# A change to a kernel

A Trainium2 kernel in raw Bass. Each change is traced through the code before it is run; then its result is given, and at the end why.

## The inputs

From the reference program:

~~~python
D_MODEL = 1024
BATCH = 1
SEQ = 128
DEPTH = 1
DEC_BATCH = 1
DEC_SEQ = 256
PAST_LEN = 128
GRID_W = 64
D_MIX = D_MODEL
D_RNN = D_MIX // 2
D_FOURIER = D_MIX - D_RNN
RNN_HEADS = 8
RNN_HEAD_DIM = D_RNN // RNN_HEADS
CONV_W = 4
CONV_LEFT = 2
RG_C = 8.0
FOURIER_GROUPS = 4
FOURIER_GROUP_DIM = D_FOURIER // FOURIER_GROUPS
D_IN = 2 * D_RNN + D_FOURIER
N_GROUPS = 4
EXPERTS_PER_GROUP = 4
N_EXPERTS = N_GROUPS * EXPERTS_PER_GROUP
TOP_K = 2
D_EXPERT = D_MODEL // 2
ALPHA = (2.0 * DEPTH) ** 0.25
BETA = (8.0 * DEPTH) ** -0.25
LN_EPS = 1e-5
N_MOD = 6
kernel_name = "hybrid_rglru_fnet_hmoe_flow_step"
~~~

The reference program's inputs, by name, type and shape:

~~~text
x_prompt: float32 [1, 128, 1024]
x_sample: float32 [1, 256, 1024]
state_rglru: float32 [1, 1, 2, 512]
c: float32 [1, 1024]
c_ctx: float32 [1024]
ln_in_g: float32 [1024]
ln_in_b: float32 [1024]
w_ada: float32 [1, 1024, 6144]
b_ada: float32 [1, 6144]
w_in: float32 [1, 1024, 1536]
conv_w: float32 [1, 4, 512]
conv_b: float32 [1, 512]
rg_wa: float32 [1, 2, 8, 64, 64]
rg_ba: float32 [1, 2, 512]
rg_wi: float32 [1, 2, 8, 64, 64]
rg_bi: float32 [1, 2, 512]
rg_lam: float32 [1, 2, 512]
fn_w: float32 [1, 4, 128, 128]
fn_b: float32 [1, 512]
w_out: float32 [1, 1024, 1024]
ln1_g: float32 [1, 1024]
ln1_b: float32 [1, 1024]
router_g_w: float32 [1, 1024, 4]
router_g_b: float32 [1, 4]
router_e_w: float32 [1, 1024, 16]
router_e_b: float32 [1, 16]
ex_w_gate: float32 [1, 16, 1024, 512]
ex_w_up: float32 [1, 16, 1024, 512]
ex_w_down: float32 [1, 16, 512, 1024]
ln2_g: float32 [1, 1024]
ln2_b: float32 [1, 1024]
~~~

## The kernel

This version passes the check below. Parts that the changes do not touch are left out, as marked.

~~~python
from contextlib import ExitStack
import numpy as np
import concourse.bass as bass
from concourse import mybir
F32 = mybir.dt.float32
F32R = mybir.dt.float32r
BF16 = mybir.dt.bfloat16
I32 = mybir.dt.int32
ALU = mybir.AluOpType
ACT = mybir.ActivationFunctionType
AX = mybir.AxisListType
P = 128
D = 1024
KD = D // P
SEQ = 128
LAT = 256
TOK = SEQ + LAT
NT = TOK // P
DR = D // 2
CR = DR // P
FG = 4
NE = 16
NG = 4
EPG = NE // NG
FE = D // 2
KF = FE // P
# ... lines 27 to 29 left out
W = SEQ + 3 + LAT + 1
# ... lines 31 to 33 left out
XW = W + 3
UNIT = 4096
RING = 6
# ... lines 37 to 44 stand in the diff
NU = 3 * NE
LAST = NE - 1
G2_AT = NE - 3
C_ID = 0
C_COD16 = 128
# ... lines 50 to 56 stand in the diff
F_TRI = F_LAT + 2 * 512
NDFT = F_TRI + 2 * P
# ... lines 59 to 61 left out
def constants():
    c = np.zeros((P, NCONST), np.float32)
    c[:, C_ID:C_ID + P] = np.eye(P)
    c[:, C_IOTA:C_IOTA + NSLOT] = np.arange(NSLOT)
# ... lines 66 to 73 stand in the diff
    def dft(n):
        a = 2 * np.pi * (np.outer(np.arange(n), np.arange(n)) % n) / n
        return np.cos(a) / np.sqrt(n), np.sin(a) / np.sqrt(n)
# ... lines 77 to 92 left out
def build(nc, t):
    ctx = ExitStack()
    with ctx:
        def sem(name):
            return ctx.enter_context(nc.semaphore(name))
        def at(name, off, shape, dt=F32):
            return nc.alloc_sbuf_tensor_at(name, shape, dt, offset=off)
        base = (nc._sbuf_addr_for_side("left") + 31) // 32 * 32
        RB = UNIT * 4
# ... lines 102 to 105 left out
        place = [o]
        def keep(name, shape, dt=F32):
            n = int(np.prod(shape[1:])) * (2 if dt == BF16 else 4)
            n = (n + 31) // 32 * 32
            place[0] += n
            return at(name, place[0] - n, shape, dt)
        cst = keep("cst", [P, NCONST])
        tri_ones = keep("tri_ones", [P, 2, P], BF16)
# ... lines 114 to 119 stand in the diff
        cond32 = keep("cond32", [P, KD, 32])
# ... lines 121 to 126 stand in the diff
        pw = keep("pw", [P, 2, NT])
        wk = keep("wk", [P, 2, NT])
# ... lines 129 to 151 stand in the diff
        Prow = at("Prow", A0 + 9216, [P, 2, TOK])
        selA = at("selA", A0 + 26624, [P, 2, HS])
        xTa = at("xTa", A0 + 12288, [P, KD // 2, XCOL])
        xTb = at("xTb", rows0, [P, KD // 2, XCOL])
        assert 12288 + KD // 2 * XCOL * 4 <= 26624 and KD // 2 * XCOL * 4 <= 16384
        xs = [at("xs0", A0 + 26624, [P, KD, CAP]), at("xs1", A0 + 30720, [P, KD, CAP])]
        sg = at("sg", A0 + 34816, [P, FE])
        hid = at("hid", A0 + 36864, [P, FE])
        hTs = at("hTs", A0 + 38912, [P, KF, CAP])
        selT = [at("selT0", A0 + 40960, [P, TOK], F32R), at("selT1", A0 + 70016, [P, TOK], F32R)]
# ... lines 162 to 169 stand in the diff
        ln2 = at("ln2", rows0 + 6 * D * 4, [P, 2, D])
        hT = at("hT", B0, [P, KD, W])
# ... lines 172 to 179 stand in the diff
        dft = at("dft", o, [P, NDFT]); o += NDFT * 4
        fnw = at("fnw", o, [P, FG, P]); o += FG * P * 4
        hfb = at("hfb", o, [P, 2, W]); o += 2 * W * 4
# ... lines 183 to 196 left out
        PS = ctx.enter_context(nc.psum_tensor("PS", [P, 8, 512], F32))
        s = {n: sem(n) for n in (
            "const_in iota_in rowA_in rowB_in lnin_in wbd_in smallw_in ln1_in ln2_in rtr_in cols_ps "
            "cols_sb cond_done zeroed ln_xhat xT_ps xT_sb mrow_sb modT_ps mod_sb h_done win_ps win_sb "
            "conv_done gate_ps gate_act rec_v mult_done q_done ta_done sq_done scan_done gelu_t gelu_th "
            "gelu_done yr_done z_ps z_sb f_ps f_sb yf_ps yf_sb row_ps row_sb mix_ps x1n "
# ... lines 203 to 209 stand in the diff
            "out_done var_done root_done").split()}
        pos_in = [sem(f"pos_in{i}") for i in range(NT - 1)]
# ... lines 212 to 215 left out
        def need(eng, name, value):
            if isinstance(value, int) and value <= 0:
                return
            eng.wait_ge(s[name], value)
        def p1_loaded(eng, u):
            slot = (u + 1) % RING
            eng.wait_ge(ring_in[slot], 16 * ((u + 1) // RING + (slot > 0)))
# ... lines 223 to 252 left out
        def loaded(eng, v):
            eng.wait_ge(ring_in[v % SLOTS], 16 * (ring_base[v % SLOTS] + v // SLOTS + 1))
# ... lines 255 to 258 left out
        def tokens_of(eng, e):
            return eng.value_load(cnt[0:1, 1 + e:2 + e], min_val=0, max_val=TOK)
        def fork(eng, n, few, many):
            with eng.If(n > HALF):
                many()
            with eng.Else():
                few()
# ... lines 266 to 284 stand in the diff
                tokens = t["x_prompt"][0] if i == 0 else t["x_sample"][0, (i - 1) * P:i * P]
                sp.dma_start(xn[:, i, :], tokens).then_inc(x_in[i], 16)
                if i > 0:
                    sp.dma_start(pos[:, i - 1, :], t["pos"][(i - 1) * P:i * P]).then_inc(pos_in[i - 1], 16)
            for u, (src, c0) in enumerate(p1_units):
                if u >= RING:
                    sp.wait_ge(s["p1_used"], used_before.get(u, u + 1 - RING))
                sp.dma_start(unit3(ring[(u + 1) % RING]), src[:, :, c0:c0 + 512]).then_inc(ring_in[(u + 1) % RING], 16)
# ... lines 293 to 300 left out
                if u == 12:
                    sp.dma_start(cst[:, C_IOTA:], t["const"][:, C_IOTA:]).then_inc(s["iota_in"], 16)
            for v, e, j in order:
# ... lines 304 to 307 left out
                else:
                    sp.wait_ge(s["unit_used"], v - SLOTS + 1)
                sp.dma_start(weights(v, D if j == 2 else 512), experts[j][:, e]).then_inc(ring_in[v % SLOTS], 16)
            sp.wait_ge(s["unit_used"], NU - SLOTS + 1)
# ... lines 312 to 314 left out
            most = most_of(sp)
            def again(k, pb, e):
                sp.wait_ge(s["ov_acc"], k * NT + 1)
                for j in range(3):
                    sp.dma_start(unit3(ring[j], D if j == 2 else 512),
                                 experts[j][:, bass.ds(e, 1)].rearrange("p a k n -> p (a k) n")).then_inc(s["ov_in"], 16)
            overflow(sp, most, again)
            for i in range(NT):
                sp.wait_ge(s["fin_done"], i + 1)
                dst = t["y_prompt"][0] if i == 0 else t["y_sample"][0, (i - 1) * P:i * P]
                sp.dma_start(dst, y12[:, i, :]).then_inc(s["out_done"], 16)
            sp.wait_ge(s["out_done"], 16 * NT)
        @block.scalar
        def _(act):
            n_step = [0]
# ... lines 330 to 333 left out
            def link(ins):
                n_step[0] += 1
                ins.then_inc(s["act_step"], 1)
                act.wait_ge(s["act_step"], n_step[0])
            act.dma_start(rowA[0:NA, :], t["colsA"]).then_inc(s["rowA_in"], 16)
            act.dma_start(cst[:, 0:C_IOTA], t["const"][:, 0:C_IOTA]).then_inc(s["const_in"], 16)
            act.dma_start(rowB[0:NB, :], t["colsB"]).then_inc(s["rowB_in"], 16)
            act.wait_ge(s["cols_sb"], 1)
            for q, c0 in enumerate((A_CTX, A_C)):
                act.activation(cond[:, :, q], cols[:, c0:c0 + KD], ACT.Exp, scale=-1.0).then_inc(s["cond_done"], 1)
# ... lines 344 to 393 left out
            for w in range(12):
# ... lines 395 to 401 left out
                src = PS[:, w % 4, 0:W]
# ... lines 403 to 410 left out
                if w >= 8:
# ... lines 412 to 415 left out
                    act.copy(Z[:, c % 2, 2, :], PS[:, 7, 0:256]).then_inc(s["z_sb"], 1)
# ... lines 417 to 420 left out
            act.copy(tri_ones[:, :, :], dft[:, F_TRI:].rearrange("p (a n) -> p a n", n=P)).then_inc(s["tri_done"], 1)
            for n in range(4, 10):
                ada_rows(n)
            act.wait_ge(s["yr_done"], CR)
            for r in range(6):
                act.wait_ge(s["row_ps"], r + 1)
                act.copy(rows[:, r, :], PS[:, 6:8, :].rearrange("p a n -> p (a n)")).then_inc(s["row_sb"], 1)
# ... lines 428 to 436 left out
            def h2_high(i):
# ... lines 438 to 440 left out
                act.copy(h2H[:, i, :], tts[i]).then_inc(s["h2hi"], 1)
# ... lines 442 to 454 left out
            def x_out(n):
                h, k = n // KD, n % KD
                act.wait_ge(s["disp_ps"], n + 1)
                dst = (xTa if k < KD // 2 else xTb)[:, k % (KD // 2), h * HS:(h + 1) * HS]
                act.copy(dst, PS[:, 4 + n % 4, 0:HS]).then_inc(s["disp_sb"], 1)
# ... lines 460 to 466 left out
            act.copy(Prow[:, :, :], PS[:, 2:4, 0:TOK]).then_inc(s["prow_sb"], 1)
            for n in range(KD, 2 * KD):
# ... lines 469 to 475 stand in the diff
                    act.wait_ge(s["disp_sb"], 2 * KD)
                    act.wait_ge(s["sel_done"], 2 * NT)
# ... lines 478 to 497 stand in the diff
                    used(act, unit(e - 1, 2))
# ... lines 499 to 519 stand in the diff
                    used(act, unit(NE - 2, 0))
                act.wait_ge(s["g2_ps"], n + 1)
                act.copy(g2r[:, n // 2, (n % 2) * 512:(n % 2 + 1) * 512], PS[:, 7, :]).then_inc(s["g2_sb"], 1)
# ... lines 523 to 537 left out
            most = most_of(act)
            def again(k, pb, e):
                off = act.value_load(cnt[0:1, bass.ds(pb * NE + e + 1 + NE, 1)], min_val=0, max_val=NSLOT)
                act.wait_ge(s["ov_acc"], k * NT + 1)
                act.copy(xs[0][:, 0:KD // 2, :], xTa[:, :, bass.ds(off, CAP)])
                act.copy(xs[0][:, KD // 2:, :], xTb[:, :, bass.ds(off, CAP)]).then_inc(s["ov_xs"], 1)
                act.wait_ge(s["ov_g"], k + 1)
                act.activation(sg[:, :], PS[:, 0, :], ACT.Tanh, scale=0.5).then_inc(s["ov_sg"], 1)
                act.wait_ge(s["ov_ht"], k + 1)
                act.copy(hTs[:, :, :], PS[:, 2, :].rearrange("p (c n) -> p c n", n=P)).then_inc(s["ov_hts"], 1)
                act.wait_ge(s["ov_y"], k + 1)
                act.copy(yh[:, :], PS[:, 3:5, :].rearrange("p a n -> p (a n)")).then_inc(s["ov_yh"], 1)
# ... lines 550 to 553 left out
        def _(dve):
            n_step = [0]
            n_norm = [0]
            def step(ins):
                n_step[0] += 1
                ins.then_inc(s["dve_step"], 1)
            def link(ins):
                step(ins)
                dve.wait_ge(s["dve_step"], n_step[0])
# ... lines 563 to 615 left out
            def modulate(hf):
# ... lines 617 to 629 left out
                for k in range(k0, k0 + 4):
                    for q, (c0, n) in enumerate(SEG):
                        last = dve.tensor_scalar(hT[:, k, c0:c0 + n], hT[:, k, c0:c0 + n], cmod[:, 0, k, q:q + 1],
# ... lines 633 to 773 left out
            dve.tensor_tensor(rs[:, 4, :], rs[:, 2, :], rs[:, 1, :], ALU.subtract).then_inc(s["assign_done"], 1)
            link(dve.tensor_tensor_scan(rt[:, 3].rearrange("p i e -> p (i e)"), cst[:, C_SEG:C_SEG + NT * NE],
                                        rt[:, 4].rearrange("p i e -> p (i e)"), 0.0, ALU.mult, ALU.add))
            dve.tensor_tensor(before16[:, :, :], rt[:, 3], rt[:, 4], ALU.subtract).then_inc(s["assign_done"], 1)
# ... lines 778 to 783 left out
            dve.wait_ge(s["dve_step"], n_step[0] - 1)
            step(dve.tensor_reduce(pw[:, 0, :], rt[:, 3], AX.X, ALU.add))
            step(dve.tensor_reduce(pw[:, 1, :], rt[:, 4], AX.X, ALU.add))
            dve.wait_ge(s["dve_step"], n_step[0])
            dve.nop().then_inc(s["pw_done"], 1)
            def pick(m):
                h, i = m // NT, m % NT
                need(dve, "sel_done", m - 1)
                dve.tensor_scalar(selA[:, m % 2, :], cst[:, C_IOTA + h * HS:C_IOTA + (h + 1) * HS], pw[:, 0, i:i + 1],
                                  None, ALU.is_equal).then_inc(s["selA_done"], 1)
# ... lines 794 to 808 left out
            tot, off = totoff[:, 0, :], totoff[:, 1, :]
            link(dve.tensor_reduce(small[:, 0:1], tot, AX.X, ALU.max))
# ... lines 811 to 818 stand in the diff
                row = cst[:, C_ROW + q:C_ROW + q + 1]
                link(dve.tensor_scalar(io[:, q, :], off, row, 1.0, ALU.add, ALU.add))
# ... lines 821 to 826 stand in the diff
            link(dve.tensor_tensor(rs[:, 6, :], rs[:, 6, :], rs[:, 7, :], ALU.mult))
            link(dve.reciprocal(wk[:, 0, :], rs[:, 6, :]))
            link(dve.tensor_tensor(wk[:, 1, :], wk[:, 0, :], rs[:, 5, :], ALU.mult))
            step(dve.tensor_tensor(rt[:, 3], oh1, wide(wk[:, 0, :], NE), ALU.mult))
            link(dve.tensor_tensor(rt[:, 4], oh2, wide(wk[:, 1, :], NE), ALU.mult))
            dve.tensor_tensor(comb[:, :, :], rt[:, 3], rt[:, 4], ALU.add).then_inc(s["comb_done"], 1)
            counts = {}
            def silu(e):
                counts[e] = tokens_of(dve, e)
                dve.wait_ge(s["sg_done"], e + 1)
                fork(dve, counts[e],
# ... lines 838 to 845 stand in the diff
                need(dve, "ht_ps", e)
                fork(dve, counts[e],
# ... lines 848 to 929 stand in the diff
                dve.wait_ge(s["ov_sg"], k + 1)
                dve.scalar_tensor_tensor(out=sg[:, :], in0=sg[:, :], scalar=1.0, in1=PS[:, 0, :],
                                         op0=ALU.add, op1=ALU.mult).then_inc(s["ov_silu"], 1)
                dve.wait_ge(s["ov_silu"], k + 1)
                dve.wait_ge(s["ov_u"], k + 1)
# ... lines 935 to 944 stand in the diff
                for i in range(NT):
# ... lines 946 to 951 left out
                    dve.tensor_tensor(y12[:, i, :], y12[:, i, :], gsum[:, :], ALU.add).then_inc(s["ov_acc"], 1)
# ... lines 953 to 969 left out
        def _(pool):
            n_step = [0]
            def link(ins):
                n_step[0] += 1
                ins.then_inc(s["pool_step"], 1)
                pool.wait_ge(s["pool_step"], n_step[0])
# ... lines 976 to 980 left out
            pool.memset(hT[:, :, W - 1:W], 0.0).then_inc(s["zeroed"], 1)
# ... lines 982 to 986 left out
            pool.wait_ge(s["conv_done"], CR)
# ... lines 988 to 1008 left out
            pool.dma_start(t["new_state"], strow[0:2 * CR, :]).then_inc(s["st_out"], 16)
            pool.wait_ge(s["st_out"], 16)
            pool.wait_ge(s["lg_ps"], 1)
# ... lines 1012 to 1017 stand in the diff
            pe.wait_ge(s["const_in"], 16)
# ... lines 1019 to 1021 left out
            pe.transpose(PS[:, 0, NA:NA + NB], rowB[0:NB, :], cst[0:NB, C_ID:C_ID + NB]).then_inc(s["cols_ps"], 1)
# ... lines 1023 to 1036 left out
            def ada_cols(n):
                c0 = ADA[n][0] * KD + 4 * ADA[n][1]
                if n in ADA_GROUPS:
                    pe.wait_ge(s["mod_sb"], n)
# ... lines 1041 to 1151 left out
            def row(r, j, q):
# ... lines 1153 to 1206 left out
            pe.transpose(PS[0:8, 2, 128:256], stin[:, 0:8], ident).then_inc(s["st_ps"], 1)
# ... lines 1208 to 1219 left out
            def dispatch(n):
                h, k = n // KD, n % KD
                if n >= 4:
                    pe.wait_ge(s["disp_sb"], n - 3)
# ... lines 1224 to 1233 left out
            pe.wait_ge(s["mod_sb"], 12)
# ... lines 1235 to 1238 left out
            for q in range(2):
                for i in range(NT):
                    mm = pe.matmul(PS[:, 2 + q, i * P:(i + 1) * P], pw[:, q, i:i + 1].broadcast_to([P, P]), ident,
                                   start=True, stop=True)
# ... lines 1243 to 1248 stand in the diff
                if j == 0:
                    counts[e] = tokens_of(pe, e)
                    need(pe, "silu_done", e)
                    pe.wait_ge(s["xs_ready"], e + 1)
# ... lines 1253 to 1256 left out
                def few():
                    for k in range(KD):
# ... lines 1259 to 1280 stand in the diff
                need(pe, "yh_done", e)
                need(pe, "yl_done", e)
                loaded(pe, v)
                w = weights(v, D)
                def few():
                    for f in range(KF):
                        x = hTs[:, f % 2, HALF * (f // 2):HALF * (f // 2 + 1)]
# ... lines 1288 to 1333 stand in the diff
                                   start=True, stop=True)
                mm.then_inc(s["g2_ps"], 1)
            pe.wait_ge(s["route_done"], 1)
# ... lines 1337 to 1368 stand in the diff
                for j in range(2):
# ... lines 1370 to 1384 left out
                pe.wait_ge(s["ov_sel"], k + 1)
# ... lines 1386 to 1420 left out
~~~

## The check

Each version is built for the chip and then run in the instruction-level simulator with its race detector on. The run must end, and the outputs must be finite and agree with the reference within bounds. A version can fail by a data race, a semaphore race, a deadlock, NaN or inf, wrong values, a read of memory that it has not written, or a refusal by the build. The simulator fills memory that was never written with NaN and refuses most reads of bytes that still belong to an earlier tile.

## Change 1, to the kernel above

~~~diff
--- before.py
+++ after.py
@@ -37,8 +37,12 @@
 SLOTS = 7
 NP1 = 17
 HALF = P // 2
+EXTRA = 32
+FIRST = HALF + EXTRA
 CAP = P
-PASSES = TOK // CAP
+PASSES = 1 + -(-(TOK - FIRST) // CAP)
+PAIRS = NE // 2
+PAIR_AT = 1 + NE + PASSES * NE
 NSLOT = 2 * TOK
 HS = NSLOT // 2
 XCOL = NSLOT + CAP
@@ -50,7 +54,7 @@
 C_COD4 = C_COD16 + 16
 C_SUM = C_COD4 + 4
 C_ROW = C_SUM + 2
-C_SEG = C_ROW + 4
+C_SEG = C_ROW + 1 + PASSES
 C_IOTA = C_SEG + 3 * NE
 NCONST = C_IOTA + NSLOT
 F_CH, F_CTX, F_LAT = 0, 256, 512
@@ -66,8 +70,9 @@
     c[:, C_COD16:C_COD16 + NE] = NE - np.arange(NE)
     c[:, C_COD4:C_COD4 + NG] = NG - np.arange(NG)
     c[:, C_ROW] = np.arange(P) % HALF
-    for pb in range(PASSES):
-        c[:, C_ROW + 1 + pb] = np.arange(P) + pb * CAP
+    c[:, C_ROW + 1] = HALF + np.arange(P) % EXTRA
+    for pb in range(1, PASSES):
+        c[:, C_ROW + 1 + pb] = np.arange(P) + FIRST + (pb - 1) * CAP
     c[:, C_SEG:C_SEG + 3 * NE] = (np.arange(3 * NE) % NE != 0)
     for q in range(2):
         c[q::32, C_SUM + q] = 1
@@ -114,6 +119,7 @@
         marks16 = keep("marks16", [P, NT, NE], BF16)
         before16 = keep("before16", [P, NT, NE], BF16)
         modT = keep("modT", [P, 6 * KD, 2])
+        yx0 = place[0]
         mrow = keep("mrow", [P, 512])
         cols = keep("cols", [P, NA + NB])
         cond = keep("cond", [P, KD, 2])
@@ -121,6 +127,7 @@
         cmod = keep("cmod", [P, 2, KD, 2])
         bga = keep("bga", [P, 16])
         spl = keep("spl", [P, 6, 8])
+        yx_end = place[0]
         stat = keep("stat", [P, NT, 16])
         stin = keep("stin", [P, 16])
         small = keep("small", [P, 8])
@@ -129,23 +136,30 @@
         comb = keep("comb", [P, NT, NE])
         totoff = keep("totoff", [P, 2, NE])
         io = keep("io", [P, 1 + PASSES, NE])
-        cnt = keep("cnt", [P, 1 + NE + PASSES * NE], I32)
+        cnt = keep("cnt", [P, PAIR_AT + PAIRS], I32)
+        wp = keep("wp", [P, PAIRS])
+        wx = keep("wx", [P, 1])
+        wacc = keep("wacc", [P, 2])
+        io_pair = keep("io_pair", [P, 2, PAIRS])
+        selx0 = place[0]
         strow = keep("strow", [P, P])
         wr = keep("wr", [P, KD, NG + NE])
         rb = keep("rb", [P, NG + NE])
         lg = keep("lg", [P, NT, NG + NE])
-        router0 = place[0]
         rt = keep("rt", [P, 8, NT, NE])
         rs = keep("rs", [P, 12, NT])
-        seltmp = at("seltmp", router0, [P, TOK])
         A0 = place[0]
+        yx = at("yx", yx0, [P, D], F32R)
+        selx = at("selx", selx0, [P, TOK], F32R)
+        assert yx0 + 4096 <= yx_end and selx0 + 1536 <= A0
+        wrow = cst[:, C_IOTA:C_IOTA + NSLOT].rearrange("p (q n) -> p q n", q=2)
         tts3 = at("tts3", A0 + 6144, [P, NT, D])
         tts = [tts3[:, i, :] for i in range(NT)]
         h2T = at("h2T", A0 + 18432, [P, KD, TOK])
         h2H = at("h2H", A0 + 30720, [P, NT, D], F32R)
         h2L = at("h2L", A0 + 43008, [P, NT, D], F32R)
         B0 = A0 + 39296
-        rows0 = A0 + 55680
+        rows0 = A0 + 55296
         end = rows0 + 8 * D * 4
         assert end <= base + nc.sbuf_bytes_remaining
         sel = at("sel", A0, [P, NT, NSLOT], F32R)
@@ -162,8 +176,6 @@
         y12 = at("y12", A0 + 43008, [P, NT, D])
         yh = at("yh", A0, [P, D], F32R)
         yl = at("yl", A0 + 4096, [P, D], F32R)
-        yh2 = at("yh2", A0 + 30720, [P, D], F32R)
-        yl2 = at("yl2", A0 + 34816, [P, D], F32R)
         gsum = at("gsum", A0 + 26624, [P, D])
         ring.append(at("ring6", rows0 + 4 * D * 4, [P, UNIT]))
         g2r = at("g2r", rows0 + 4 * D * 4, [P, 2, D])
@@ -172,8 +184,9 @@
         mixT = at("mixT", B0 + 6272, [P, CR, TOK])
         FTs = at("FTs", B0 + KD * W * 4, [P, 2, TOK])
         rtmp = at("rtmp", B0 + KD * W * 4, [P, 2, W])
-        assert KD * W * 4 + 2 * W * 4 <= RB and 6272 + CR * TOK * 4 <= KD * W * 4 and B0 + RB == rows0
-        o = B0 + RB
+        assert KD * W * 4 + 2 * W * 4 <= RB and 6272 + CR * TOK * 4 <= KD * W * 4
+        assert B0 + KD * W * 4 + 2 * W * 4 <= rows0
+        o = rows0
         gr = at("gr", o, [P, CR, W]); o += CR * W * 4
         xf = at("xf", o, [P, FG, W]); o += FG * W * 4
         Z = at("Z", o, [P, 2, NT, 2 * P]); o += 2 * NT * 2 * P * 4
@@ -203,7 +216,8 @@
             "x1_done h2_done mod2_done h2hi h2lo h2T_ps h2T_sb lg_ps assign_done rank_ps route_done "
             "pos_pool p1_used state_done st_ps st_row st_out tri_done dve_step act_step pool_step "
             "pw_done selA_done sel_done prow_ps prow_sb disp_ps disp_sb tail0 io_done comb_done "
-            "unit_used xs_ready sg_done silu_done hid_done ht_ps hts_done yh_done yl_done selA2 selT_done "
+            "unit_used xs_ready sg_done silu_done hid_done ht_ps hts_done yh_done yl_done selT_half selT_done "
+            "wrow_ps wrow_sb wsum selx_done yx_zero "
             "c_ps acc_done main_done ov_in ov_xs ov_g ov_u ov_sg ov_silu ov_hid ov_ht ov_hts ov_y ov_yh "
             "ov_yl ov_selA ov_sel ov_c ov_part ov_acc "
             "g2_ps g2_sb fin_done "
@@ -266,19 +280,19 @@
         def most_of(eng):
             return eng.value_load(cnt[0:1, 0:1], min_val=0, max_val=TOK)
         def overflow(eng, most, body):
-            with eng.If(most > CAP):
+            with eng.If(most > FIRST):
                 with eng.Fori(1, PASSES) as pb:
-                    with eng.If(most > pb * CAP):
+                    with eng.If(most > pb * CAP - (CAP - FIRST)):
                         with eng.Fori(0, NE) as e:
                             body(pb * NE + e - NE, pb, e)
-        def c_banks(e, i):
-            if e == LAST:
-                return (5, 0, 3)[i]
-            if e == LAST - 1:
-                return (0, 5, 0)[i]
-            return 5
-        def y_parts(e):
-            return (yh2, yl2) if e == LAST else (yh, yl)
+        def c_banks(t, i):
+            return (5, 0, 3)[i] if t == PAIRS - 1 else 5
+        def slots_of(e):
+            return slice(HALF * (e % 2), HALF * (e % 2 + 1))
+        def extra_slots(e, low):
+            return slice(HALF * (e % 2) + EXTRA * low, HALF * (e % 2) + EXTRA * low + EXTRA)
+        def larger_of(eng, t):
+            return eng.value_load(cnt[0:1, PAIR_AT + t:PAIR_AT + t + 1], min_val=0, max_val=TOK)
         @block.sync
         def _(sp):
             for i in range(NT):
@@ -469,7 +483,7 @@
                 x_out(n)
             counts = {}
             def x_in(e):
-                n = counts[e] = tokens_of(act, e)
+                counts[e] = tokens_of(act, e)
                 off = act.value_load(cnt[0:1, 1 + NE + e:2 + NE + e], min_val=0, max_val=NSLOT)
                 dst = xs[e % 2]
                 if e == 0:
@@ -478,20 +492,16 @@
                     act.wait_ge(s["tail0"], 1)
                 if e >= 2:
                     used(act, unit(e - 2, 1))
-                def few():
-                    act.copy(dst[:, 0:KD // 2, 0:HALF], xTa[:, :, bass.ds(off, HALF)])
-                    act.copy(dst[:, KD // 2:, 0:HALF], xTb[:, :, bass.ds(off, HALF)]).then_inc(s["xs_ready"], 1)
-                def many():
-                    act.copy(dst[:, 0:KD // 2, :], xTa[:, :, bass.ds(off, CAP)])
-                    act.copy(dst[:, KD // 2:, :], xTb[:, :, bass.ds(off, CAP)]).then_inc(s["xs_ready"], 1)
-                fork(act, n, few, many)
+                act.copy(dst[:, 0:KD // 2, 0:FIRST], xTa[:, :, bass.ds(off, FIRST)])
+                act.copy(dst[:, KD // 2:, 0:FIRST], xTb[:, :, bass.ds(off, FIRST)]).then_inc(s["xs_ready"], 1)
             def gate_tanh(e):
                 used(act, unit(e, 0))
                 need(act, "hid_done", e)
                 fork(act, counts[e],
                      lambda: act.activation(sg[:, 0:FE // 2], PS[:, 0, 0:FE // 2], ACT.Tanh, scale=0.5)
                      .then_inc(s["sg_done"], 1),
-                     lambda: act.activation(sg[:, :], PS[:, 0, :], ACT.Tanh, scale=0.5).then_inc(s["sg_done"], 1))
+                     lambda: act.activation(sg[:, 0:3 * P], PS[:, 0, 0:3 * P], ACT.Tanh, scale=0.5)
+                     .then_inc(s["sg_done"], 1))
             def hid_out(e):
                 act.wait_ge(s["ht_ps"], e + 1)
                 if e:
@@ -499,21 +509,34 @@
                 fork(act, counts[e],
                      lambda: act.copy(hTs[:, 0:2, :], PS[:, 2, 0:2 * P].rearrange("p (c n) -> p c n", n=P))
                      .then_inc(s["hts_done"], 1),
-                     lambda: act.copy(hTs[:, :, :], PS[:, 2, :].rearrange("p (c n) -> p c n", n=P))
+                     lambda: act.copy(hTs[:, 0:3, :], PS[:, 2, 0:3 * P].rearrange("p (c n) -> p c n", n=P))
                      .then_inc(s["hts_done"], 1))
             def y_out(e):
                 used(act, unit(e, 2))
-                if e < LAST:
-                    need(act, "c_ps", NT * e)
-                need(act, "yl_done", e)
+                need(act, "c_ps", NT * (e // 2))
+                act.wait_ge(s["selT_done"], e // 2 + 1)
+                act.wait_ge(s["selx_done"], e // 2 + 1)
+                act.wait_ge(s["yx_zero"], e + 1)
                 if e == 0:
                     act.wait_ge(s["disp_sb"], 2 * KD)
-                dst = y_parts(e)[0]
-                fork(act, counts[e],
-                     lambda: act.copy(dst[:, 0:512], PS[:, 3, :]).then_inc(s["yh_done"], 1),
-                     lambda: act.copy(dst[:, :], PS[:, 3:5, :].rearrange("p a n -> p (a n)")).then_inc(s["yh_done"], 1))
+                rows_ = slots_of(e)
+                w = wp[rows_, e // 2:e // 2 + 1]
+                def half(h):
+                    return act.activation(yh[rows_, 512 * h:512 * (h + 1)], PS[HALF * h:HALF * (h + 1), 3, :], ACT.Copy,
+                                          scale=w)
+                half(0)
+                def many():
+                    half(1)
+                    to = extra_slots(e, 0)
+                    for j in range(4):
+                        last = act.activation(yx[to, 256 * j:256 * (j + 1)], PS[EXTRA * j:EXTRA * (j + 1), 4, 0:256], ACT.Copy,
+                                              scale=wx[to, :])
+                    last.then_inc(s["yh_done"], 1)
+                fork(act, counts[e], lambda: half(1).then_inc(s["yh_done"], 1), many)
             x_in(0)
             x_in(1)
+            act.wait_ge(s["wrow_ps"], 1)
+            act.copy(wrow, PS[:, 2:4, 0:TOK]).then_inc(s["wrow_sb"], 1)
             gate_tanh(0)
             def g2_copy(n):
                 if n == 0:
@@ -811,8 +834,9 @@
             step(dve.tensor_copy(cnt[:, 0:1], small[:, 0:1]))
             step(dve.tensor_copy(cnt[:, 1:1 + NE], tot))
             for pb in range(PASSES):
-                step(dve.tensor_scalar(cnt[:, 1 + NE + pb * NE:1 + NE + (pb + 1) * NE], off, float(pb * CAP),
-                                       float(NSLOT), ALU.add, ALU.min))
+                step(dve.tensor_scalar(cnt[:, 1 + NE + pb * NE:1 + NE + (pb + 1) * NE], off,
+                                       float(FIRST + (pb - 1) * CAP) if pb else 0.0, float(NSLOT), ALU.add, ALU.min))
+            step(dve.tensor_tensor(cnt[:, PAIR_AT:], tot[:, 0::2], tot[:, 1::2], ALU.max))
             dve.wait_ge(s["dve_step"], n_step[0])
             dve.nop().then_inc(s["route_done"], 1)
             for q in range(1 + PASSES):
@@ -821,6 +845,10 @@
                 link(dve.scalar_tensor_tensor(out=io[:, q, :], in0=tot, scalar=row, in1=io[:, q, :], op0=ALU.is_gt,
                                               op1=ALU.mult))
                 dve.tensor_scalar(io[:, q, :], io[:, q, :], -1.0, None, ALU.add).then_inc(s["io_done"], 1)
+            dve.wait_ge(s["io_done"], 1 + PASSES)
+            for h in range(2):
+                rows_ = slice(HALF * h, HALF * (h + 1))
+                dve.tensor_copy(io_pair[rows_, :, :], io[rows_, 0:2, h::2]).then_inc(s["io_done"], 1)
             dve.wait_ge(s["pos_pool"], 2)
             link(dve.tensor_reduce(rs[:, 6, :], rt[:, 6, :, 0:NG], AX.X, ALU.add))
             link(dve.tensor_scalar(rs[:, 7, :], rs[:, 5, :], 1.0, None, ALU.add))
@@ -838,8 +866,9 @@
                      lambda: dve.scalar_tensor_tensor(out=sg[:, 0:FE // 2], in0=sg[:, 0:FE // 2], scalar=1.0,
                                                       in1=PS[:, 0, 0:FE // 2], op0=ALU.add, op1=ALU.mult)
                      .then_inc(s["silu_done"], 1),
-                     lambda: dve.scalar_tensor_tensor(out=sg[:, :], in0=sg[:, :], scalar=1.0, in1=PS[:, 0, :],
-                                                      op0=ALU.add, op1=ALU.mult).then_inc(s["silu_done"], 1))
+                     lambda: dve.scalar_tensor_tensor(out=sg[:, 0:3 * P], in0=sg[:, 0:3 * P], scalar=1.0,
+                                                      in1=PS[:, 0, 0:3 * P], op0=ALU.add, op1=ALU.mult)
+                     .then_inc(s["silu_done"], 1))
             def hidden(e):
                 used(dve, unit(e, 1))
                 dve.wait_ge(s["silu_done"], e + 1)
@@ -848,82 +877,110 @@
                      lambda: dve.scalar_tensor_tensor(out=hid[:, 0:FE // 2], in0=sg[:, 0:FE // 2], scalar=0.5,
                                                       in1=PS[:, 1, 0:FE // 2], op0=ALU.mult, op1=ALU.mult)
                      .then_inc(s["hid_done"], 1),
-                     lambda: dve.scalar_tensor_tensor(out=hid[:, :], in0=sg[:, :], scalar=0.5, in1=PS[:, 1, :],
-                                                      op0=ALU.mult, op1=ALU.mult).then_inc(s["hid_done"], 1))
-            def choose(e):
-                if e == 0:
-                    dve.wait_ge(s["io_done"], 1 + PASSES)
-                    dve.wait_ge(s["prow_sb"], 1)
+                     lambda: dve.scalar_tensor_tensor(out=hid[:, 0:3 * P], in0=sg[:, 0:3 * P], scalar=0.5,
+                                                      in1=PS[:, 1, 0:3 * P], op0=ALU.mult, op1=ALU.mult)
+                     .then_inc(s["hid_done"], 1))
+            def slot_weights(row, dst):
+                for q in range(2):
+                    step(dve.scalar_tensor_tensor(out=PS[:, 7, 0:TOK], in0=Prow[:, q, :], scalar=row, in1=wrow[:, q, :],
+                                                  op0=ALU.is_equal, op1=ALU.mult, accum_out=wacc[:, q:q + 1]))
+                    dve.wait_ge(s["dve_step"], n_step[0])
+                dve.tensor_tensor(dst, wacc[:, 0:1], wacc[:, 1:2], ALU.add).then_inc(s["wsum"], 1)
+            def choose(t):
+                if t == 0:
+                    dve.wait_ge(s["io_done"], 3 + PASSES)
+                    dve.wait_ge(s["wrow_sb"], 1)
                     dve.wait_ge(s["comb_done"], 1)
                     dve.wait_ge(s["disp_sb"], 2 * KD)
-                need(dve, "selT_done", e)
-                need(dve, "c_ps", NT * (e - 1))
-                def rows_of(q):
-                    dve.tensor_scalar(seltmp[:, :], Prow[:, 0, :], io[:, q, e:e + 1], None, ALU.is_equal)\
-                        .then_inc(s["selA2"], 1)
-                    dve.wait_ge(s["selA2"], e + 1)
-                    dve.scalar_tensor_tensor(out=selT[e % 2][:, :], in0=Prow[:, 1, :], scalar=io[:, q, e:e + 1],
-                                             in1=seltmp[:, :], op0=ALU.is_equal, op1=ALU.add).then_inc(s["selT_done"], 1)
-                fork(dve, counts[e], lambda: rows_of(0), lambda: rows_of(1))
+                need(dve, "c_ps", NT * (t - 1))
+                row = io_pair[:, 0, t:t + 1]
+                slot_weights(row, wp[:, t:t + 1])
+                m = selT[t % 2]
+                link(dve.tensor_scalar(m[:, :], Prow[:, 0, :], row, None, ALU.is_equal))
+                dve.scalar_tensor_tensor(out=m[:, :], in0=Prow[:, 1, :], scalar=row, in1=m[:, :].bitcast(F32),
+                                         op0=ALU.is_equal, op1=ALU.add).then_inc(s["selT_done"], 1)
+            def choose_extra(t):
+                if t == 0:
+                    dve.wait_ge(s["st_out"], 16)
+                need(dve, "c_ps", NT * t)
+                def some():
+                    row = io_pair[:, 1, t:t + 1]
+                    for q in range(2):
+                        link(dve.scalar_tensor_tensor(out=PS[:, 7, 0:TOK], in0=Prow[:, q, :], scalar=row,
+                                                      in1=wrow[:, q, :], op0=ALU.is_equal, op1=ALU.mult,
+                                                      accum_out=wacc[:, q:q + 1]))
+                    link(dve.tensor_tensor(wx[:, :], wacc[:, 0:1], wacc[:, 1:2], ALU.add))
+                    link(dve.tensor_scalar(selx[:, :], Prow[:, 0, :], row, None, ALU.is_equal))
+                    dve.scalar_tensor_tensor(out=selx[:, :], in0=Prow[:, 1, :], scalar=row, in1=selx[:, :].bitcast(F32),
+                                             op0=ALU.is_equal, op1=ALU.add).then_inc(s["selx_done"], 1)
+                fork(dve, larger_of(dve, t), lambda: dve.nop().then_inc(s["selx_done"], 1), some)
             def y_low(e):
                 dve.wait_ge(s["yh_done"], e + 1)
-                high, low = y_parts(e)
-                fork(dve, counts[e],
-                     lambda: dve.tensor_tensor(low[:, 0:512], PS[:, 3, :], high[:, 0:512].bitcast(F32), ALU.subtract)
-                     .then_inc(s["yl_done"], 1),
-                     lambda: dve.tensor_tensor(low[:, :], PS[:, 3:5, :].rearrange("p a n -> p (a n)"),
-                                               high[:, :].bitcast(F32), ALU.subtract).then_inc(s["yl_done"], 1))
-            def gather(e, i):
-                dve.wait_ge(s["c_ps"], NT * e + i + 1)
-                b = c_banks(e, i)
+                rows_ = slots_of(e)
+                w = wp[rows_, e // 2:e // 2 + 1]
+                def half(h):
+                    to = slice(512 * h, 512 * (h + 1))
+                    return dve.scalar_tensor_tensor(out=yl[rows_, to], in0=PS[HALF * h:HALF * (h + 1), 3, :], scalar=w,
+                                                    in1=yh[rows_, to].bitcast(F32), op0=ALU.mult, op1=ALU.subtract)
+                half(0)
+                def many():
+                    half(1)
+                    high = extra_slots(e, 0)
+                    for j in range(4):
+                        to = slice(256 * j, 256 * (j + 1))
+                        last = dve.scalar_tensor_tensor(out=yx[extra_slots(e, 1), to], in0=PS[EXTRA * j:EXTRA * (j + 1), 4, 0:256],
+                                                        scalar=wx[high, :], in1=yx[high, to].bitcast(F32),
+                                                        op0=ALU.mult, op1=ALU.subtract)
+                    last.then_inc(s["yl_done"], 1)
+                fork(dve, counts[e], lambda: half(1).then_inc(s["yl_done"], 1), many)
+            def gather(t, i):
+                dve.wait_ge(s["c_ps"], NT * t + i + 1)
+                b = c_banks(t, i)
                 src = PS[:, b:b + 2, :].rearrange("p a n -> p (a n)")
-                if e == 0:
-                    dve.tensor_scalar(y12[:, i, :], src, comb[:, i, e:e + 1], None, ALU.mult).then_inc(s["acc_done"], 1)
+                if t == 0:
+                    dve.tensor_copy(y12[:, i, :], src).then_inc(s["acc_done"], 1)
                 else:
-                    dve.wait_ge(s["acc_done"], NT * (e - 1) + i + 1)
-                    dve.scalar_tensor_tensor(out=y12[:, i, :], in0=src, scalar=comb[:, i, e:e + 1], in1=y12[:, i, :],
-                                             op0=ALU.mult, op1=ALU.add).then_inc(s["acc_done"], 1)
+                    dve.wait_ge(s["acc_done"], NT * (t - 1) + i + 1)
+                    dve.tensor_tensor(y12[:, i, :], src, y12[:, i, :], ALU.add).then_inc(s["acc_done"], 1)
             def settle(i):
                 m = y12[:, i, :]
                 if i == 0:
                     dve.wait_ge(s["g2_sb"], 4)
-                dve.wait_ge(s["acc_done"], NT * (LAST - 1) + i + 1)
+                dve.wait_ge(s["acc_done"], NT * (PAIRS - 2) + i + 1)
                 link(dve.tensor_tensor(m, m, g2r[:, 1 if i else 0, :], ALU.mult))
                 step(dve.scalar_tensor_tensor(out=m, in0=xn[:, i, :], scalar=ALPHA, in1=m, op0=ALU.mult, op1=ALU.add))
-            def gather_z(e, i):
-                b = c_banks(e, i)
-                dve.wait_ge(s["c_ps"], NT * e + i + 1)
+            def gather_z(t, i):
+                b = c_banks(t, i)
+                dve.wait_ge(s["c_ps"], NT * t + i + 1)
                 dve.wait_ge(s["dve_step"], n_step[0])
-                dve.scalar_tensor_tensor(out=gsum[:, :], in0=PS[:, b:b + 2, :].rearrange("p a n -> p (a n)"),
-                                         scalar=comb[:, i, e:e + 1], in1=g2r[:, 1 if i else 0, :],
-                                         op0=ALU.mult, op1=ALU.mult).then_inc(s["acc_done"], 1)
-                dve.wait_ge(s["acc_done"], NT * e + i + 1)
+                dve.tensor_tensor(gsum[:, :], PS[:, b:b + 2, :].rearrange("p a n -> p (a n)"),
+                                  g2r[:, 1 if i else 0, :], ALU.mult).then_inc(s["acc_done"], 1)
+                dve.wait_ge(s["acc_done"], NT * t + i + 1)
                 step(dve.tensor_tensor(y12[:, i, :], y12[:, i, :], gsum[:, :], ALU.add))
             silu(0)
             hidden(0)
+            choose(0)
             for e in range(LAST):
+                t = e // 2
+                folds_in = e % 2 == 0 and e
                 silu(e + 1)
-                if e:
-                    gather(e - 1, 0)
+                if folds_in:
+                    gather(t - 1, 0)
                 hidden(e + 1)
-                choose(e)
-                if e:
-                    gather(e - 1, 1)
-                if e == LAST - 1:
-                    choose(LAST)
+                if folds_in:
+                    gather(t - 1, 1)
+                    gather(t - 1, 2)
+                if e % 2 == 0:
+                    choose_extra(t)
                 y_low(e)
-                if e:
-                    gather(e - 1, 2)
-            gather(LAST - 1, 0)
-            settle(0)
+                if e % 2 == 0 and t + 1 < PAIRS:
+                    choose(t + 1)
+            for i in range(NT):
+                settle(i)
             y_low(LAST)
-            gather(LAST - 1, 1)
-            gather(LAST - 1, 2)
-            settle(1)
-            settle(2)
             most = most_of(dve)
             for i in range(NT):
-                gather_z(LAST, i)
+                gather_z(PAIRS - 1, i)
             dve.wait_ge(s["dve_step"], n_step[0])
             dve.nop().then_inc(s["ov_acc"], 1)
             def again(k, pb, e):
@@ -935,10 +992,10 @@
                 dve.scalar_tensor_tensor(out=hid[:, :], in0=sg[:, :], scalar=0.5, in1=PS[:, 1, :],
                                          op0=ALU.mult, op1=ALU.mult).then_inc(s["ov_hid"], 1)
                 row = io[:, bass.ds(pb + 1, 1), bass.ds(e, 1)].rearrange("p a b -> p (a b)")
-                dve.tensor_scalar(seltmp[:, :], Prow[:, 0, :], row, None, ALU.is_equal).then_inc(s["ov_selA"], 1)
+                dve.tensor_scalar(selT[0][:, :], Prow[:, 0, :], row, None, ALU.is_equal).then_inc(s["ov_selA"], 1)
                 dve.wait_ge(s["ov_selA"], k + 1)
-                dve.scalar_tensor_tensor(out=selT[0][:, :], in0=Prow[:, 1, :], scalar=row,
-                                         in1=seltmp[:, :], op0=ALU.is_equal, op1=ALU.add).then_inc(s["ov_sel"], 1)
+                dve.scalar_tensor_tensor(out=selT[0][:, :], in0=Prow[:, 1, :], scalar=row, in1=selT[0][:, :].bitcast(F32),
+                                         op0=ALU.is_equal, op1=ALU.add).then_inc(s["ov_sel"], 1)
                 dve.wait_ge(s["ov_yh"], k + 1)
                 dve.tensor_tensor(yl[:, :], PS[:, 3:5, :].rearrange("p a n -> p (a n)"),
                                   yh[:, :].bitcast(F32), ALU.subtract).then_inc(s["ov_yl"], 1)
@@ -1012,6 +1069,13 @@
             pool.wait_ge(s["h2lo"], NT)
             pool.memset(xTa[:, :, NSLOT:], 0.0)
             pool.memset(xTb[:, :, NSLOT:], 0.0).then_inc(s["tail0"], 1)
+            pool.wait_ge(s["disp_sb"], 2 * KD)
+            pool.wait_ge(s["mod_sb"], 12)
+            pool.wait_ge(s["tail0"], 1)
+            for e in range(NE):
+                need(pool, "yx_zero", e)
+                need(pool, "c_ps", NT * (e // 2))
+                pool.memset(yx[slots_of(e), :].bitcast(F32), 0.0).then_inc(s["yx_zero"], 1)
         @block.tensor
         def _(pe):
             ident = cst[:, C_ID:C_ID + P]
@@ -1243,6 +1307,13 @@
             mm.then_inc(s["prow_ps"], 1)
             for n in range(KD, 2 * KD):
                 dispatch(n)
+            pe.wait_ge(s["comb_done"], 1)
+            pe.wait_ge(s["prow_sb"], 1)
+            for q in range(2):
+                for i in range(NT):
+                    mm = pe.matmul(PS[:, 2 + q, i * P:(i + 1) * P], wk[:, q, i:i + 1].broadcast_to([P, P]), ident,
+                                   start=True, stop=True)
+            mm.then_inc(s["wrow_ps"], 1)
             counts = {}
             def project_in(e, j):
                 v = unit(e, j)
@@ -1259,22 +1330,25 @@
                         for h in range(2):
                             mm = pe.matmul(PS[HALF * h:HALF * (h + 1), j, 0:FE // 2], x[:, k, 0:HALF],
                                            w[:, k, h * (FE // 2):(h + 1) * (FE // 2)], start=(k == 0), stop=(k == KD - 1))
+                    return mm
+                def many():
+                    few()
+                    for k in range(KD):
+                        for q in range(4):
+                            mm = pe.matmul(PS[EXTRA * q:EXTRA * (q + 1), j, FE // 2:FE // 2 + P], x[:, k, HALF:FIRST],
+                                           w[:, k, q * P:(q + 1) * P], start=(k == 0), stop=(k == KD - 1))
                     mm.then_inc(s["unit_used"], 1)
-                def many():
-                    for k in range(KD):
-                        mm = pe.matmul(PS[:, j, :], x[:, k, :], w[:, k, :], start=(k == 0), stop=(k == KD - 1))
-                    mm.then_inc(s["unit_used"], 1)
-                fork(pe, counts[e], few, many)
+                fork(pe, counts[e], lambda: few().then_inc(s["unit_used"], 1), many)
             def turn(e):
                 pe.wait_ge(s["hid_done"], e + 1)
                 need(pe, "hts_done", e)
                 if e == 0:
-                    pe.wait_ge(s["prow_sb"], 1)
+                    pe.wait_ge(s["wrow_sb"], 1)
                 def tiles(n):
                     for c in range(n):
                         mm = pe.transpose(PS[:, 2, c * P:(c + 1) * P], hid[:, c * P:(c + 1) * P], ident)
                     mm.then_inc(s["ht_ps"], 1)
-                fork(pe, counts[e], lambda: tiles(2), lambda: tiles(4))
+                fork(pe, counts[e], lambda: tiles(2), lambda: tiles(3))
             def project_out(e):
                 v = unit(e, 2)
                 pe.wait_ge(s["hts_done"], e + 1)
@@ -1288,46 +1362,41 @@
                         for h in range(2):
                             mm = pe.matmul(PS[HALF * h:HALF * (h + 1), 3, :], x, w[:, f, h * 512:(h + 1) * 512],
                                            start=(f == 0), stop=(f == KF - 1))
+                    return mm
+                def many():
+                    few()
+                    for f in range(KF):
+                        for q in range(4):
+                            mm = pe.matmul(PS[EXTRA * q:EXTRA * (q + 1), 4, 0:256], hTs[:, 2, EXTRA * f:EXTRA * (f + 1)],
+                                           w[:, f, q * 256:(q + 1) * 256], start=(f == 0), stop=(f == KF - 1))
                     mm.then_inc(s["unit_used"], 1)
-                def many():
-                    for f in range(KF):
-                        for h in range(2):
-                            mm = pe.matmul(PS[:, 3 + h, :], hTs[:, f, :], w[:, f, h * 512:(h + 1) * 512],
-                                           start=(f == 0), stop=(f == KF - 1))
-                    mm.then_inc(s["unit_used"], 1)
-                fork(pe, counts[e], few, many)
-            def combine(e, i):
+                fork(pe, counts[e], lambda: few().then_inc(s["unit_used"], 1), many)
+            larger = {}
+            def combine(t, i):
                 if i == 0:
-                    pe.wait_ge(s["yh_done"], e + 1)
-                    pe.wait_ge(s["yl_done"], e + 1)
-                    pe.wait_ge(s["selT_done"], e + 1)
-                if e < LAST - 1:
-                    need(pe, "acc_done", NT * e + i)
-                elif e == LAST - 1:
-                    if i == 0:
-                        pe.wait_ge(s["hid_done"], NE)
-                    else:
-                        pe.wait_ge(s["acc_done"], NT * e + i - 1)
-                elif i < NT - 1:
-                    pe.wait_ge(s["acc_done"], NT * e + i - 1)
-                m = selT[e % 2]
-                b = c_banks(e, i)
-                parts = y_parts(e)
-                def few():
-                    for q, part in enumerate(parts):
-                        for h in range(2):
-                            mm = pe.matmul(PS[:, b + h, :], m[HALF * h:HALF * (h + 1), i * P:(i + 1) * P],
-                                           part[HALF * h:HALF * (h + 1), 0:512], start=(q == 0), stop=(q == 1))
-                    mm.then_inc(s["c_ps"], 1)
-                def many():
-                    for q, part in enumerate(parts):
-                        for h in range(2):
-                            mm = pe.matmul(PS[:, b + h, :], m[:, i * P:(i + 1) * P], part[:, h * 512:(h + 1) * 512],
-                                           start=(q == 0), stop=(q == 1))
-                    mm.then_inc(s["c_ps"], 1)
-                fork(pe, counts[e], few, many)
+                    larger[t] = larger_of(pe, t)
+                    pe.wait_ge(s["yh_done"], 2 * t + 2)
+                    pe.wait_ge(s["yl_done"], 2 * t + 2)
+                    pe.wait_ge(s["selT_done"], t + 1)
+                if t < PAIRS - 1:
+                    need(pe, "acc_done", NT * t + i)
+                else:
+                    pe.wait_ge(s["acc_done"], NT * t)
+                m = selT[t % 2][:, i * P:(i + 1) * P]
+                b = c_banks(t, i)
+                def first(part, start):
+                    for h in range(2):
+                        mm = pe.matmul(PS[:, b + h, :], m, part[:, h * 512:(h + 1) * 512], start=start, stop=not start)
+                    return mm
+                first(yh, True)
+                with pe.If(larger[t] > HALF):
+                    for h in range(2):
+                        pe.matmul(PS[:, b + h, :], selx[:, i * P:(i + 1) * P], yx[:, h * 512:(h + 1) * 512],
+                                  start=False, stop=False)
+                first(yl, False).then_inc(s["c_ps"], 1)
             def g2_row(n):
                 need(pe, "g2_sb", n)
+                pe.wait_ge(s["selT_done"], PAIRS)
                 for k in range(KF):
                     mm = pe.matmul(PS[:, 7, k * P:(k + 1) * P],
                                    modT[:, G2 * KD + 4 * (n % 2) + k, n // 2:n // 2 + 1].broadcast_to([P, P]), ident,
@@ -1337,32 +1406,30 @@
             project_in(0, 0)
             project_in(0, 1)
             for e in range(LAST):
+                folds_in = e % 2 == 0 and e
                 project_in(e + 1, 0)
-                if e:
-                    combine(e - 1, 0)
+                if folds_in:
+                    combine(e // 2 - 1, 0)
                 if e == G2_AT:
                     g2_row(0)
                 turn(e)
                 if e == G2_AT:
                     g2_row(1)
                 project_in(e + 1, 1)
-                if e:
-                    combine(e - 1, 1)
+                if folds_in:
+                    combine(e // 2 - 1, 1)
                 if e == G2_AT:
                     g2_row(2)
                 project_out(e)
-                if e:
-                    combine(e - 1, 2)
+                if folds_in:
+                    combine(e // 2 - 1, 2)
                 if e == G2_AT:
                     g2_row(3)
             turn(LAST)
-            combine(LAST - 1, 0)
             most = most_of(pe)
             project_out(LAST)
-            combine(LAST - 1, 1)
-            combine(LAST - 1, 2)
             for i in range(NT):
-                combine(LAST, i)
+                combine(PAIRS - 1, i)
             def again(k, pb, e):
                 pe.wait_ge(s["ov_xs"], k + 1)
                 pe.wait_ge(s["ov_in"], k * 48 + 48)
~~~

### Trace

1. Hunks in order.
- Constants: `EXTRA = 32`, `FIRST = 96`, PASSES 3 to 4, `PAIRS = 8`, `PAIR_AT = 81`; C_SEG, C_IOTA and NCONST move by one column.
- `constants()`: row columns for 64+p%32, then 96 onward.
- SBUF: yx over mrow..spl, selx over strow..rt, new wp, wx, wacc, io_pair; `wrow` over the iota columns; rows0 384 bytes lower; yh2, yl2, seltmp gone.
- Semaphores wrow_ps, wrow_sb, wsum, selx_done, yx_zero, selT_half in; selA2 out.
- overflow threshold, `c_banks(t, i)`, slot helpers.
- Scalar: x_in copies 96 columns; tanh, hTs and y_out reshaped, with scaling; wrow copy.
- Vector: cnt pair maxima, io_pair, choose, choose_extra (bank 7 scratch), y_low, gather per pair.
- Pool: yx memsets.
- Tensor: wrow matmuls, 32-column extra tiles, three transposes, pair combine, g2_row wait.

2. Space. C_ROW = 150, so NCONST goes 970 to 971. 3880 and 3884 bytes both round to 3904. io 256 to 320 (+64), cnt 260→288 to 356→384 (+96), wp, wx, wacc 32 each, io_pair 64: growth 320. rows0 falls by 384 relative to A0, so `end` falls by 64. Space closes.

3. Does the lowered rows0 overlap a neighbour? y12 and h2L end at 43008+12288 = 55296, exactly rows0. hT plus rtmp end at 39296+12416+3104 = 54816. xTb takes 14336 bytes and ends at A0+69632; selT1 is 70016..71552; ring6 begins at 71680. No overlap.

4. selx is 1536 bytes. strow 512, wr 640, rb 96 and lg 256 make 1504, so selx enters the first 32 bytes of rt. Is rt live? Its last shown reader is the comb arithmetic on Vector; choose(0) waits `comb_done`, and choose_extra comes later. Scalar's part was awaited by `pos_pool` 2.

5. yx is 4096 bytes over mrow, cols, cond, cond32, cmod, bga, spl, bounded by an assertion. The first writer is the Pool memset after `disp_sb` 16, `mod_sb` 12 and `tail0`. g2_row reads modT, which lies before yx0. Some readers of cols are in omitted lines; every shown use precedes these waits.

6. wrow overwrites iota. Who still reads iota? The picks do, and x_in(0) waits `sel_done` 6 before Scalar reaches the wrow copy. Overflow uses io, not iota. C_ROW and C_SEG lie below C_IOTA. The matmul of broadcast wk with the identity gives wk[token] along the free axis; `comb_done` follows both wk writes. Banks 2 and 3 were drained under `prow_sb`, and turn(0) waits `wrow_sb`. Closed.

7. Extra tile layout. project_in: x[:, k, 64:96] gives 32 output partitions at 32q, columns 256..383, holding hidden q*128+col. The start flag clears bank × quadrant bits, but few() has finished accumulating and the Trainium skill's PSUM page says only bits are cleared, not data. Interleaved q groups occupy different quadrants. Transpose 2 yields hTs[:, 2, 32q+tok] for hidden q*128+p; project_out pairs it with w[:, f]. Bank 4 then holds output q*256.. at partitions 32q. y_out places j at 256j. Correct.

8. Operand rules. In y_low, scalar `wx[high, :]` and in1 `yx[high, to]` share a start, as do wp and yh rows. The other input is PSUM, so the VectorE page's two-SBUF-input rule is met. choose uses Prow, wrow and io_pair, all from partition 0; its PSUM output is fp32. Scalar's scale starts at another partition than its PSUM input; the Trainium skill does not say that is forbidden.

9. Selection values. io_pair rows 0..63 take even experts, 64..127 odd. Column 1 is `off` plus 64+p%32, alike for high and low rows, and -1 where tot ≤ row. An expert with at most 64 tokens beside a larger partner gives zero selx rows and memset yx rows. Unwritten yx? y_out(e) waits `yx_zero` e+1, and combine waits `yh_done` 2t+2. Both halves are finite.

10. Weights. No one waits on wsum. Is wp ready for Scalar? Its write precedes the linked tensor_scalar and the selT_done operation on the Vector queue, strict FIFO by the skill. y_low reads wp after `yh_done`, behind later Vector work and waits, so the stale-scalar hazard is absent. wx is linked. wacc's second use follows a linked operation.

11. Waits, first trips. DVE: silu(0), hidden(0), choose(0), then e=0: silu(1), hidden(1), choose_extra(0), y_low(0), choose(1) with c_ps 0. y_out(0) needs selT_done 1, selx_done 1, yx_zero 1: all available. e=2: combine(0,0) needs yl_done 2; gather(0,0) precedes hidden(3); combine(0,1) needs acc 1, combine(0,2) acc 2. c_ps 3 arrives after project_out(2), which needs only yl_done 2, and releases choose_extra(1), Pool's memset and y_out(2). No cycle.

12. Middle and last. choose(7) runs at e=12 with c_ps ≥ 18, already issued at PE's e=12. g2_row at 13 waits selT_done 8, reachable. At e=14 combine(6,·) brings c_ps to 21 and gathers bring acc_done to 21. The last pair waits acc_done 21 and yl_done 16, then uses banks 5/6, 0/1, 3/4, all read by then. gather_z makes 22..24.

13. Bank 7. choose_extra(7) writes it at e=14; could Scalar's fourth g2 copy still be reading? Tensor's g2 writes precede c_ps 21. silu(15) waits `sg_done` 16, set by gate_tanh(15). Scalar's g2 copy placement is in omitted lines; if within turn 13 it precedes gate_tanh(15) in FIFO order. Not settled on the page, but no printed line contradicts it.

14. Buffer reuse. selT[t%2] is rewritten at c_ps 3(t-1), after combine(t-2). selx and wx are rewritten at c_ps 3t, yh at c_ps 3(e//2). Each wait covers the last reader.

15. Overflow. pb=1 needs most > 96, offset 96, io index 2: consistent; 96+3*128 covers 384. Its selT[0] in-place write waits ov_selA. comb remains for its unscaled yh.

16. Combine. yh opens with start, the optional selx product neither opens nor closes, yl closes. The weights are already in yh, yl and yx, so plain additions suffice. settle scales by gate after acc 18+i+1.

17. Weighing: no printed line yields a fault. The riskiest access is yx's reuse of early scratch, closed by the memset's `mod_sb` and `disp_sb` waits together with `act.wait_ge(s["yx_zero"], e + 1)`; the bank 7 scratch against the last g2 copy is the residual doubt, as a possible data race. The forecast is that the version should pass.

Verdict before the run: it passes the check (chance of passing: 77 in 100).

### Result

The version deadlocked.

~~~text
DeadlockException: Deadlock detected!
simulate(): machine quiescent with 10 timeline(s) still parked — deadlock:
  Core 0: DVE waits for an instruction of its own.
  The program has branches, so an instruction said to be still to come may never run.
  Core 0: DVE is stuck at I-2528 (TensorScalarPtr, kernel.py:885): dve_step (Sem164) is 195 and must be >= 199. DVE I-2528 (TensorScalarPtr, kernel.py:885) would add 1, but DVE is stuck at it; 57 more instructions would add to it.
  Core 0: PL is stuck at I-3408 (Memset, kernel.py:1078): c_ps (Sem193) is 6 and must be >= 9. PE I-5742 (Matmult, kernel.py:1389) would add 1, but comes 80 instructions after I-5651, where PE is stuck; 17 more instructions would add to it.
  Core 0: PE is stuck at I-5651 (EventSemaphore, just before kernel.py:1331): silu_done (Sem180) is 6 and must be >= 7. DVE I-2546 (TensorScalarPtr, kernel.py:869) would add 1, but comes 8 instructions after I-2528, where DVE is stuck; 19 more instructions would add to it.
  Core 0: ACT is stuck at I-1021 (EventSemaphore, just before kernel.py:503): unit_used (Sem177) is 20 and must be >= 21. PE I-5701 (Matmult, kernel.py:1338) would add 1, but comes 49 instructions after I-5651, whe
~~~

## Trying a fix

DVE's line says I-2528 finds `dve_step` at 195 and needs 199: four short. In `choose_extra`, `some()` calls `link` four times: twice in the q loop, once for `wx`, once for `selx`. Building the branch always raises `n_step[0]` by 4, but the other arm adds nothing to `dve_step`. `silu_done` 6 and `c_ps` 6 place DVE at e=4: pair 2 skipped `some()`, so the second product in `slot_weights` of `choose(3)` awaits a count that never comes. PE lacks `silu_done` 7, Pool `c_ps` 9, ACT `unit_used` 21; the message is cut there. The new `fork` line in `choose_extra` set this off. A repair must make both arms add four while keeping the skip. The other printed Vector forks contain no `step` or `link`.

~~~diff
--- before.py
+++ after.py
@@ -914,5 +914,9 @@
                     dve.scalar_tensor_tensor(out=selx[:, :], in0=Prow[:, 1, :], scalar=row, in1=selx[:, :].bitcast(F32),
                                              op0=ALU.is_equal, op1=ALU.add).then_inc(s["selx_done"], 1)
-                fork(dve, larger_of(dve, t), lambda: dve.nop().then_inc(s["selx_done"], 1), some)
+                def none():
+                    for _ in range(4):
+                        dve.nop().then_inc(s["dve_step"], 1)
+                    dve.nop().then_inc(s["selx_done"], 1)
+                fork(dve, larger_of(dve, t), none, some)
             def y_low(e):
                 dve.wait_ge(s["yh_done"], e + 1)
~~~

Either arm now adds four to `dve_step`, matching `n_step[0]`, so `choose(3)` and every later self-wait can pass. The nops cannot stand in for unfinished work: `choose(t)` ended its counted steps with a `link` that waited. The skipped pair reads neither `selx` nor a new `wx`. What remains is what the deadlock hid: the bank 7 scratch of `choose_extra(7)` against the last g2 copy, and the overflow passes. Both look ordered, so a pass is likely. Chance of passing: 77 in 100.

The patched version passed the check.

The run confirms that balancing `dve_step` on both branches ends the deadlock and that no further fault shows on these inputs; the patched version was not run on a chip. The patch cures the fault and gives up nothing of the change, since the skipped work stays skipped. "Both look ordered" rests, for the last g2 copy, on Scalar's left-out lines. Nothing shows whether the overflow passes ran. The demand that both arms add four was too strict: the steps in the branch could instead be counted on another semaphore that both arms raise alike, as the old `choose` did with `selA2`, and `dve_step` be left alone on both arms.

## Why change 1 failed

The rule comes from the code: `link` raises `n_step[0]` once when its instruction is emitted, whichever branch later runs, so each branch has to add to `dve_step` as much as `n_step[0]` rose while all the branches were built, before the next wait after the join. Before the change, both branches of `choose` called `rows_of`, which raised `selA2` and `selT_done` equally. A chip would hang too on such a routing (not run), since the debugging page of the Trainium skill lists an unsatisfiable semaphore wait as a cause of hangs.

The trace in hindsight. What step 10 says of `wx` holds on the branch that writes it, but it stopped at "wx is linked" without asking what `link` does to `n_step[0]` when its branch is not taken. Step 11 then closed with "No cycle", and step 12 called the later waits reachable, without running either `choose_extra` branch against `dve_step`. Step 12's conclusion fails on this routing: Vector stops in `choose(3)`, so `choose(7)` never runs. Step 17 is false too, since the printed lines do yield a fault and the version does not pass. Step 9 had considered an expert with at most 64 tokens, but only beside a larger partner, not a pair where both are small.

Two printed lines, read with the four `link` calls in `some()`, were enough to show it: `n_step[0] += 1` inside `step`, and `fork(dve, larger_of(dve, t), lambda: dve.nop().then_inc(s["selx_done"], 1), some)`. The recounted space sums in steps 2 to 4 hold. The bank 7 doubt of step 13 is not what the message reports, and the patched version passed with that order unchanged.

To carry over. When a change puts instructions counted by a build-time counter inside a runtime branch, add up each semaphore's increments on every branch and compare them with the counts that the waits on it ask for, inside the branches and after the join.
